# A change to a kernel

A Trainium2 kernel in raw Bass. Each change is traced through the code before it is run; then its result is given, and at the end why.

## The inputs

From the reference program:

~~~python
D_MODEL = 1024
BATCH = 1
SEQ = 1024
DEPTH = 1
DEC_BATCH = 8
DEC_SEQ = 16
PAST_LEN = 256
CHUNK = 64
HEAD_DIM = 64
D_MIX = D_MODEL
D_FOX = D_MIX // 4
H_FOX = D_FOX // HEAD_DIM
D_BAND = D_MIX // 4
H_BAND = D_BAND // HEAD_DIM
D_LRU = D_MIX // 2
LRU_BLOCKS = 8
LRU_BW = D_LRU // LRU_BLOCKS
LRU_CONV = 4
RGLRU_C = 8.0
BAND_PREV = 8
BAND_LEN = (BAND_PREV + 1) * CHUNK
BAND_KEEP = BAND_PREV * CHUNK
REL_CLIP = 128
N_REL = REL_CLIP + CHUNK
D_FF = 3 * D_MODEL
FFN_CONV = 3
FOX_QBLOCK = 128
RMS_EPS = 1e-6
NEG_INF = -1e30
ATTN_SCALE = HEAD_DIM ** -0.5
SPLIT_SIZES = (D_FOX, D_FOX, D_FOX, H_FOX, D_LRU, D_LRU, D_BAND, D_BAND, D_BAND)
N_IN = 3 * D_FOX + H_FOX + 2 * D_LRU + 3 * D_BAND
kernel_name = 'hybrid_streaming_encoder_step'
~~~

The reference program's inputs, by name, type and shape:

~~~text
x_prompt: float32 [1, 1024, 1024]
x_sample: float32 [8, 16, 1024]
cache_fox_k: float32 [1, 8, 256, 4, 64]
cache_fox_v: float32 [1, 8, 256, 4, 64]
cache_fox_logf: float32 [1, 8, 256, 4]
cache_band_k: float32 [1, 8, 256, 4, 64]
cache_band_v: float32 [1, 8, 256, 4, 64]
state_lru_h: float32 [1, 8, 512]
state_lru_conv: float32 [1, 8, 3, 512]
state_ffn_conv: float32 [1, 8, 2, 3072]
norm_g: float32 [1, 4, 1024]
w_in: float32 [1, 1024, 2564]
b_forget: float32 [1, 4]
lru_conv_w: float32 [1, 4, 512]
lru_conv_b: float32 [1, 512]
lru_wa: float32 [1, 8, 64, 64]
lru_ba: float32 [1, 512]
lru_wx: float32 [1, 8, 64, 64]
lru_bx: float32 [1, 512]
lru_lambda: float32 [1, 512]
rel_bias: float32 [1, 4, 192]
w_out: float32 [1, 1024, 1024]
w_up: float32 [1, 1024, 6144]
ffn_conv_w: float32 [1, 3, 3072]
ffn_conv_b: float32 [1, 3072]
w_down: float32 [1, 3072, 1024]
~~~

## The kernel

This version passes the check below. Parts that the changes do not touch are left out, as marked.

~~~python
from contextlib import ExitStack
import concourse.bass as bass
from concourse import mybir
F32 = mybir.dt.float32
F32R = mybir.dt.float32r
BF16 = mybir.dt.bfloat16
ALU = mybir.AluOpType
ACT = mybir.ActivationFunctionType
AX = mybir.AxisListType
P = 128
D = 1024
KD = D // P
SEQ = 1024
NPT = SEQ // P
NS, TS = 8, 16
T = SEQ + NS * TS
NT = T // P
CW = T // 3
PAST = 256
CHUNK, HD = 64, 64
H = 4
DH = H * HD
DL = 512
LT = DL // P
LCONV, FCONV = 4, 3
DFF = 3072
FT = DFF // P
FG = 2
NG = FT // FG
NREL = 192
BANDW = 640
EPS = 1e-6
QS = -(HD ** -0.5)
BIG = 1e30
START = 3e38
SK = PAST + TS
LH = LCONV - 1
LPAD = LH + SEQ + NS * (LH + TS)
LW = LPAD - LH
FH = FCONV - 1
FPAD = FH + SEQ + NS * (FH + TS)
FW = FPAD - FH
C_FQ, C_FK, C_FV, C_FA = 0, DH, 2 * DH, 3 * DH
C_X = 3 * DH + H
C_Y = C_X + DL
C_BQ = C_Y + DL
C_BK, C_BV = C_BQ + DH, C_BQ + 2 * DH
UNITS = [("x", C_X), ("x", C_X + 256), ("y", C_Y), ("y", C_Y + 256), ("fk", C_FK), ("fv", C_FV),
         ("bk", C_BK), ("bv", C_BV), ("fq", C_FQ), ("bq", C_BQ)]
KV = ("fk", "fv", "bk", "bv")
NU = len(UNITS)
MIX_OF_X = [0, 1, 6, 7]
def projection_outputs():
    outs = []
    for u, (kind, _) in enumerate(UNITS):
        first = {"x": 2 * u, "y": 2 * (u - 2)}.get(kind, 0)
        outs += [(kind, u, first + c) for c in range(3 if kind in KV else 2)]
    for j, after in enumerate(GATES_AFTER):
        at = outs.index(after) + 1
        outs[at:at] = [("gate_r", None, j), ("gate_i", None, j)]
    at = outs.index(("bv", 7, 2)) + 1
    outs[at:at] = [("fa", None, 0)]
    return outs
GATES_AFTER = [("y", 2, 1), ("fk", 4, 0), ("fv", 5, 1), ("bk", 6, 1)]
OUTS = projection_outputs()
NO = len(OUTS)
KV_OUTS = [n for n, out in enumerate(OUTS) if out[0] in KV]
def last_output(u):
    return max(n for n, o in enumerate(OUTS) if o[1] == u)
def attention_steps():
    fox = [("pf", h, i) for i in range(NPT) for h in range(H)]
    band = [("pb", h, i) for i in range(NPT) for h in range(H)]
    pairs = range(NS // 2)
    def with_keys(steps):
        n = len(steps) - 2 * len(pairs)
        mixed = [x for p in pairs for x in (("kt", p), steps[n + 2 * p], steps[n + 2 * p + 1])]
        return steps[:n] + mixed
    turns = {k: [(k, c) for c in range(3)] for k in ("kf", "kb")}
    return (turns["kf"] + fox[:20] + turns["kb"] + with_keys(fox[20:]) + [("sf", p) for p in pairs] + with_keys(band[:16]) + [("sb", p) for p in pairs]
            + band[16:])
STEPS = attention_steps()
NSTEP = len(STEPS)
REAL = [n for n, st in enumerate(STEPS) if st[0][0] != "k"]
COUNT = {n: r for r, n in enumerate(REAL)}
NREAL = len(REAL)
KEY_TURNS = [n for n, st in enumerate(STEPS) if st[0] == "kt"]
FIRST = {kind: min(n for n in REAL if STEPS[n][0] == kind) for kind in ("pf", "sf", "pb", "sb")}
LAST = {kind: max(n for n in REAL if STEPS[n][0] == kind) for kind in ("pf", "sf", "pb", "sb")}
REL_FILL_AT, SAMPLE_TABLES_AT, BAND_TABLES_AT = 9, 13, FIRST["sf"] - 12
OUT_SPLITS = [LAST["sb"] + 4 + 2 * q for q in range(6)]
def key_blocks(step):
    if step[0] == "pf":
        return 0, step[2] + 1
    first = max(0, step[2] - 4)
    return first, step[2] - first + 1
# ... lines 96 to 113 left out
STORES = stage_stores()
def stores_until(slot, s):
    return sum(len(STORES[q]) for q in range(s + 1) if q % 2 == slot)
def bank_of(q):
    return (6 + q) % 8
class Chain:
    def __init__(self, eng, sem):
        self.eng, self.sem, self.base, self.n = eng, sem, 0, 0
    def __call__(self, ins):
        self.n += 1
        ins.then_inc(self.sem, 1)
        self.eng.wait_ge(self.sem, self.base + self.n)
def encoder_step(nc, i, o):
    with ExitStack() as ctx:
        def sb(name, shape, dt=F32, stack=ctx):
            return stack.enter_context(nc.sbuf_tensor(name, shape, dt))
        def sem(name):
            return ctx.enter_context(nc.semaphore(name))
# ... lines 132 to 137 left out
        stat = sb("stat", [P, 320])
        logf = sb("logf", [P, NT, H])
        with ExitStack() as s:
            act_hi = sb("act_hi", [P, KD, T], F32R, s)
            act_lo = sb("act_lo", [P, KD, T], F32R, s)
# ... lines 143 to 158 left out
            w_hi = sb("w_hi", [P, 3, 2048], F32R, s)
            w_lo = sb("w_lo", [P, 3, 2048], F32R, s)
# ... lines 161 to 166 left out
        raw = sb("raw", [P, 2, 1024])
# ... lines 168 to 173 left out
            f_acc = sb("f_acc", [P, NT, D], F32, s)
# ... lines 175 to 202 left out
            x1 = sb("x1", [P, D], F32, s)
            y2 = sb("y2", [P, D], F32, s)
# ... lines 205 to 209 left out
        PS = ctx.enter_context(nc.psum_tensor("PS", [P, 8, 512], F32))
        x1_dram = nc.dram_tensor("x1_scratch", [T, D], F32, kind="Internal").ap()
        cum_dram = nc.dram_tensor("cum_scratch", [H, SEQ], F32, kind="Internal").ap()
        rel_dram = nc.dram_tensor("rel_scratch", [P, H * 384], F32, kind="Internal")
        kv_dram = {k + "_scr": nc.dram_tensor(k + "_scratch", [T, DH], F32, kind="Internal").ap() for k in ("bk", "bv")}
# ... lines 215 to 224 left out
        w_up = i["w_up"][0]
        w_down = i["w_down"][0]
        def rows_of(p_ap, s_ap, t):
            return p_ap[t * P:(t + 1) * P, :] if t < NPT else s_ap
        def tile_rows(ap, t0, n):
            return ap[t0 * P:(t0 + n) * P, :].rearrange("(c p) d -> p c d", p=P)
        def lru_const(k, j):
            return chan[:, 0, k * LT + j:k * LT + j + 1]
# ... lines 233 to 239 left out
        EPSC = 32
        RMIN, RSUM, RINV = 40, 42, 44
        SS1, SS2, SS3 = 48, 57, 66
        BF_ = 76
        BLK = 80
        TMP = 88
# ... lines 246 to 253 left out
        act_step = sem("act_step")
        dve_step = sem("dve_step")
# ... lines 256 to 260 left out
        lo_ready = sem("lo_ready")
        raw_loaded = [sem("raw_loaded0"), sem("raw_loaded1")]
        w_hi_ready = sem("w_hi_ready")
        w_lo_ready = sem("w_lo_ready")
# ... lines 265 to 313 left out
        mixed = sem("mixed")
# ... lines 315 to 317 left out
        y2_ready = sem("y2_ready")
        y2_turned = sem("y2_turned")
        x1_stored = sem("x1_stored")
        h2_hi = sem("h2_hi")
        h2_lo = sem("h2_lo")
        low_banks_free = sem("low_banks_free")
        high_banks_free = sem("high_banks_free")
        group_added = sem("group_added")
        gate_done = sem("gate_done")
        val_done = sem("val_done")
        gate_evac = sem("gate_evac")
# ... lines 329 to 334 left out
        added = sem("added")
# ... lines 336 to 341 left out
        stored = sem("stored")
        R_OUT = 2 * NU
        R_FFN = R_OUT + 8
        MIX_AHEAD = 3
        FIRST_SPLITS = (2, 3)
        def turned_x(t):
            b0 = 6 - 2 * (t % 2)
            return PS[:, b0:b0 + 2, :].rearrange("p b (k c) -> p (b k) c", c=P)
        block = ctx.enter_context(nc.Block())
        @block.sync
        def _(sp):
            for t in range(3):
                sp.dma_start(x_in[:, t, :], rows_of(xp, xs, t)).then_inc(x_loaded[t], 16)
                if t == 0:
                    sp.dma_start(gains[:, 0, :], i["norm_g"][0, 0:1, :].to_broadcast([P, D]))\
                      .then_inc(gain_loaded, 16)
            def load_half(r, dst, src):
                if r >= 2:
                    sp.wait_ge(w_lo_ready, r - 1)
                sp.dma_start(dst, src).then_inc(raw_loaded[r % 2], 16)
            def load_in(r):
                c0 = UNITS[r // 2][1]
                k0 = 4 * (r % 2)
                load_half(r, raw[:, r % 2, :].rearrange("p (k c) -> p k c", k=4),
                          w_in[k0 * P:(k0 + 4) * P, c0:c0 + 256].rearrange("(k p) c -> p k c", p=P))
            load_in(0)
            load_in(1)
            for t in range(3, NT):
                sp.wait_ge(y_ready, t - 2)
                sp.dma_start(x_in[:, t % 3, :], rows_of(xp, xs, t)).then_inc(x_loaded[t % 3], 16)
            for r in range(2, 2 * NU):
                load_in(r)
# ... lines 374 to 376 left out
            for q in range(8):
                r = R_OUT + q
                h, k0 = q // 4, 2 * (q % 4)
                load_half(r, raw[:, r % 2, :].rearrange("p (k c) -> p k c", k=2),
                          w_out[k0 * P:(k0 + 2) * P, h * 512:(h + 1) * 512].rearrange("(k p) c -> p k c", p=P))
            sp.wait_ge(y_ready, NT)
            for g in range(2):
                sp.dma_start(gains[:, g, :], i["norm_g"][0, 1 + g:2 + g, :].to_broadcast([P, D]))\
                  .then_inc(gain2_loaded, 16)
            for t in range(NT):
                if t == 0:
                    sp.wait_ge(att_out_used, NREAL)
                else:
                    sp.wait_ge(x1_ready, t)
                sp.dma_start(x_res[:, :], rows_of(xp, xs, t)).then_inc(res_loaded, 16)
            def load_group(g, r0):
                for c in range(FG):
                    for half in range(2):
                        r = 2 * c + half
                        sp.wait_ge(w_lo_ready, r0 + r - 1)
                        sp.dma_start(raw[:, r % 2, :].rearrange("p (k c) -> p k c", k=KD),
                                     w_up[:, bass.ds(g * (FG * P) + (half * DFF + c * P), P)]
                                     .rearrange("(k p) c -> p k c", p=P)).then_inc(raw_loaded[r % 2], 16)
                for k in range(FG):
                    sp.wait_ge(w_lo_ready, r0 + 4 + k - 1)
                    sp.dma_start(raw[:, k, :], w_down[bass.ds(g * (FG * P) + k * P, P), :])\
                      .then_inc(raw_loaded[k], 16)
            with sp.Fori(0, NG) as g:
                load_group(g, g * 6 + R_FFN)
            sp.wait_ge(y2_ready, NT)
            sp.dma_start(gains[:, 0, :], i["norm_g"][0, 3:4, :].to_broadcast([P, D])).then_inc(gain3_loaded, 16)
            sp.wait_ge(x1_stored, 16 * NT)
            sp.wait_ge(val_done, FT)
            sp.dma_start(x1_back[:, :, :], x1_dram.rearrange("(c p) d -> p c d", p=P)).then_inc(x1_loaded, 16)
            for t in range(NT):
                sp.wait_ge(y_final, t + 1)
                sp.dma_start(rows_of(yp, ys, t), f_acc[:, t, :]).then_inc(y_stored, 16)
            sp.wait_ge(y_stored, 16 * NT)
        @block.gpsimd
        def _(pool):
# ... lines 417 to 499 left out
            pool.wait_ge(rel_filled, 1)
            pool.dma_start(rel_dram.ap(), k_rows[:, 0:6, :].rearrange("p a b -> p (a b)")).then_inc(rel_stored, 16)
            pool.wait_ge(rel_stored, 16)
            pitch = H * 384
# ... lines 504 to 511 left out
            def load_cache_k(name):
                src = i[name][0].rearrange("b (k p) h d -> p b k (h d)", p=P)
                for half, dst in enumerate((cache_k_low, cache_k_high)):
                    pool.dma_start(dst[:, :, :, :], src[:, 4 * half:4 * half + 4]).then_inc(cache_k_loaded, 16)
            def load_cache_v(name):
                src = i[name][0].rearrange("b (k p) h d -> p b k (h d)", p=P)
                for half in range(2):
                    pool.dma_start(cache_v[:, 4 * half:4 * half + 4, :, :], src[:, 4 * half:4 * half + 4])\
                        .then_inc(cache_v_loaded, 16)
# ... lines 521 to 527 left out
            for t in range(NT):
                pool.wait_ge(x1_ready, t + 1)
                pool.dma_start(x1_dram[t * P:(t + 1) * P, :], x1[:, :]).then_inc(x1_stored, 16)
            pool.wait_ge(x1_loaded, 16)
            for t in range(NT):
                pool.wait_ge(f_normed, t + 1)
                pool.tensor_tensor(f_acc[:, t, :], f_acc[:, t, :], x1_back[:, t, :], ALU.add).then_inc(y_final, 1)
            pool.wait_ge(ffn_rows_ready, 6)
            pool.dma_start(o["ffn_conv_p"].rearrange("l b k c -> (l b k) c"), ffn_rows[0:FH, :]).then_inc(stored, 16)
# ... lines 537 to 539 left out
        def _(act):
            step = Chain(act, act_step)
            def norm_hi(t):
                act.wait_ge(x_turned, t + 1)
                act.activation(act_hi[:, :, t * P:(t + 1) * P], turned_x(t), ACT.Copy).then_inc(hi_ready, 1)
            def split_hi(r, dst):
                act.wait_ge(raw_loaded[r % 2], 16 * (r // 2 + 1))
                act.activation(dst, raw[:, r % 2, :], ACT.Copy).then_inc(w_hi_ready, 1)
            def split_unit_half(u, half):
                split_hi(2 * u + half, w_hi[:, u % 3, half * 1024:(half + 1) * 1024])
# ... lines 550 to 562 left out
            def split_unit(u):
                if u >= 3:
                    act.wait_ge(out_done, last_output(u - 3) + 1)
                for half in range(2):
                    split_unit_half(u, half)
            for u in range(1, 3):
                split_unit(u)
            act.wait_ge(fa_loaded, 16)
            act.activation(fa_hi[:, :, :], fa_raw[:, :, :], ACT.Copy).then_inc(fa_split, 1)
            staged = 0
            for n, (kind, u, j) in enumerate(OUTS):
                banks = PS[:, 3 * (n % 2):3 * (n % 2) + 3, :]
                if kind == "x":
                    act.wait_ge(out_done, n + 1)
                    act.activation(mix[:, MIX_OF_X[j], :].rearrange("p (b c) -> p b c", b=3), banks[:, :, 0:CW],
                                   ACT.Copy).then_inc(out_used, 1)
                    if j == 0:
                        act.wait_ge(chan_turned, 1)
# ... lines 581 to 612 left out
                elif kind in ("fq", "bq"):
# ... lines 614 to 617 left out
                    if kind == "fq" and j == 0:
                        act.wait_ge(state_turned, 1)
                        act.activation(state_rows[0:36, :], PS[0:36, 7, :], ACT.Copy).then_inc(rows_ready, 1)
                        act.wait_ge(fa_arg_ready, 1)
                        act.activation(stat[:, TMP + 72:TMP + 108], stat[:, TMP + 36:TMP + 72], ACT.Exp, scale=-1.0)\
# ... lines 623 to 630 left out
            def widths(n):
                st = STEPS[n]
                return SK if st[0][0] == "s" else P * key_blocks(st)[1]
            def turned_back(r):
                n = REAL[r]
                act.wait_ge(probs_turned, r + 1)
                if r >= 2:
                    act.wait_ge(att_out, r - 1)
                if r == 1:
                    act.wait_ge(stored, 16 * 6)
                w = 3 * P if STEPS[n][0][0] == "s" else widths(n)
                act.activation(probs_t[:, r % 2, 0:w], PS[:, 4:6, :].rearrange("p b c -> p (b c)")[:, 0:w], ACT.Copy)\
                   .then_inc(probs_t_ready, 1)
            def out_split(q):
                if q == 0:
                    act.wait_ge(att_out, COUNT[LAST["sb"]] + 1)
                split_hi(R_OUT + q, w_hi[:, q // 2, (q % 2) * 1024:(q % 2 + 1) * 1024])
            for r, n in enumerate(REAL):
                act.wait_ge(scores_used, n + 1)
                act.activation(probs[:, r % 2, 0:widths(n)], probs[:, r % 2, 0:widths(n)], ACT.Exp, scale=-1.0,
                               bias=stat[:, RMIN + r % 2:RMIN + r % 2 + 1],
                               accum_out=stat[:, RSUM + r % 2:RSUM + r % 2 + 1]).then_inc(exp_ready, 1)
                if r >= 1:
                    turned_back(r - 1)
# ... lines 655 to 658 left out
            def mix_hi(t):
                act.activation(act_hi[:, :, t * P:(t + 1) * P], mix[:, :, t * P:(t + 1) * P], ACT.Copy)\
                   .then_inc(hi_ready, 1)
            mix_hi(0)
            for q in (6, 7):
                split_hi(R_OUT + q, wx_hi[:, (q - 6) * 1024:(q - 5) * 1024])
            for t in range(1, MIX_AHEAD):
                mix_hi(t)
            def h2_half(t):
                act.wait_ge(y2_turned, t + 1)
                act.activation(act_hi[:, :, t * P:(t + 1) * P],
                               PS[:, 4:6, :].rearrange("p b (k c) -> p (b k) c", c=P), ACT.Copy).then_inc(h2_hi, 1)
            for t in range(NT):
                s0 = 2 * (t % 2)
                if t + MIX_AHEAD < NT:
                    mix_hi(t + MIX_AHEAD)
                act.wait_ge(mixed, t + 1)
                step(act.activation(PS[:, 6:8, :], PS[:, s0:s0 + 2, :], ACT.Square,
                                    accum_out=stat[:, SS1 + t:SS1 + t + 1]))
                act.activation(stat[:, SS1 + t:SS1 + t + 1], stat[:, SS1 + t:SS1 + t + 1], ACT.Sqrt, scale=1.0 / D,
                               bias=stat[:, EPSC:EPSC + 1]).then_inc(mix_sq, 1)
                act.wait_ge(x1_ready, t + 1)
                step(act.activation(PS[:, 6:8, :].rearrange("p b c -> p (b c)"), x1[:, :], ACT.Square,
                                    accum_out=stat[:, SS2 + t:SS2 + t + 1]))
                act.activation(stat[:, SS2 + t:SS2 + t + 1], stat[:, SS2 + t:SS2 + t + 1], ACT.Sqrt, scale=1.0 / D,
                               bias=stat[:, EPSC:EPSC + 1]).then_inc(x1_sq, 1)
                h2_half(t)
            def split_group_half(q, r0, k):
                act.wait_ge(raw_loaded[k % 2], q)
                act.activation(w_hi[:, k // 2, (k % 2) * 1024:(k % 2 + 1) * 1024], raw[:, k % 2, :], ACT.Copy)\
                   .then_inc(w_hi_ready, 1)
            def landed(g, k):
                return (g * 3 + (R_FFN // 2 + k // 2 + 1)) * 16
            act.wait_ge(mixed, NT)
            for k in range(6):
                split_group_half(landed(0, k), R_FFN, k)
            def ffn_tile(j, c):
                if c:
                    act.wait_ge(f_lo_ready, j)
                act.wait_ge(gate_done, j + 1)
                act.activation(gate_pad[:, FH:FH + 2 * CW].rearrange("p (b c) -> p b c", b=2), PS[:, 0:2, 0:CW],
                               ACT.Copy)
                act.activation(gate_pad[:, FH + 2 * CW:FH + SEQ], PS[:, 2, 0:SEQ - 2 * CW], ACT.Copy)
                act.activation(gate_pad[:, FH + SEQ:].rearrange("p (b c) -> p b c", b=NS)[:, :, FH:],
                               PS[:, 2, SEQ - 2 * CW:CW].rearrange("p (b c) -> p b c", b=NS), ACT.Copy)\
                   .then_inc(gate_evac, 1)
                act.wait_ge(fconv_ready, j + 1)
                act.activation(gate_conv[:, :], gate_conv[:, :], ACT.Gelu_apprx_tanh).then_inc(gelu_ready, 1)
            def ffn_hi(j, c):
                act.wait_ge(f_ready, j + 1)
                act.activation(f_hi[:, c, :], gate_pad[:, FH:FH + T], ACT.Copy).then_inc(f_hi_ready, 1)
            def ffn_group(g, more):
                for c in range(FG):
                    ffn_tile(g * FG + c, c)
                    ffn_hi(g * FG + c, c)
                    if more:
                        act.wait_ge(val_done, g * FG + (c + 1))
                        for half in range(2):
                            split_group_half(landed(g + 1, 2 * c + half), None, 2 * c + half)
                if more:
                    act.wait_ge(down_done, g * 18 + 18)
                    for k in range(4, 6):
                        split_group_half(landed(g + 1, k), None, k)
            with act.Fori(0, NG - 1) as g:
                ffn_group(g, True)
            ffn_group(NG - 1, False)
            def state_rows_out(c):
                act.wait_ge(ffn_turned, c + 1)
                act.activation(ffn_rows[:, c * 512:(c + 1) * 512], PS[0:18, bank_of(8 + c), :], ACT.Copy)\
                   .then_inc(ffn_rows_ready, 1)
            for t in range(NT):
                for c in range(6):
                    if t == (7 + c) // 2:
                        state_rows_out(c)
                act.wait_ge(added, 18 * NG + 2 * t + 2)
                step(act.activation(square3[:, :], f_acc[:, t, :], ACT.Square,
                                    accum_out=stat[:, SS3 + t:SS3 + t + 1]))
# ... lines 736 to 738 left out
        def _(dve):
            step = Chain(dve, dve_step)
            def subtract(out, a, hi):
                return dve.tensor_tensor(out, a, hi.bitcast(F32), ALU.subtract)
            def softplus_of_minus(out, z, e, n, tmp):
                q, q2, s = (stat[:, tmp + k * n:tmp + (k + 1) * n] for k in range(3))
                step(dve.tensor_scalar(q, e, 2.0, None, ALU.add))
                step(dve.reciprocal(q, q))
                step(dve.tensor_tensor(q, q, e, ALU.mult))
                step(dve.tensor_tensor(q2, q, q, ALU.mult))
                step(dve.tensor_scalar(s, q2, 1.0 / 17, None, ALU.mult))
                for k in (15, 13, 11, 9, 7, 5, 3):
                    step(dve.scalar_tensor_tensor(s, s, 1.0 / k, q2, ALU.add, ALU.mult))
                step(dve.scalar_tensor_tensor(s, s, 1.0, q, ALU.add, ALU.mult))
                step(dve.tensor_scalar(q, z, -1.0, 0.0, ALU.mult, ALU.max))
                return dve.scalar_tensor_tensor(out, s, 2.0, q, ALU.mult, ALU.add)
            def norm_lo(t):
                dve.wait_ge(hi_ready, t + 1)
                cols = slice(t * P, (t + 1) * P)
                subtract(act_lo[:, :, cols], turned_x(t), act_hi[:, :, cols]).then_inc(lo_ready, 1)
            def split_lo(r, hi, lo):
                dve.wait_ge(w_hi_ready, r + 1)
                subtract(lo, raw[:, r % 2, :], hi).then_inc(w_lo_ready, 1)
            def split_unit_half(u, half):
                cols = slice(half * 1024, (half + 1) * 1024)
                split_lo(2 * u + half, w_hi[:, u % 3, cols], w_lo[:, u % 3, cols])
# ... lines 765 to 778 left out
            def split_unit(u):
                for half in range(2):
                    split_unit_half(u, half)
# ... lines 782 to 857 left out
            def spread_queries(tile0):
                for h in range(H):
                    t, rows = h // 2, slice(64 * (h % 2), 64 * (h % 2) + 64)
                    last = dve.tensor_copy(q_blocks[rows, :, t, TS * h:TS * (h + 1)],
                                           mix[rows, tile0 + t, SEQ:T].rearrange("p (b c) -> p b c", b=NS))
                last.then_inc(q_blocks_ready, 1)
# ... lines 864 to 882 left out
            def fill_rel():
                dve.wait_ge(rel_loaded, 16)
                dve.memset(rel_rows[:, :, 127 + NREL:384], 0.0)
                dve.tensor_copy(rel_rows[:, :, 0:127], rel_rows[:, :, 127:128].to_broadcast([P, H, 127]))\
                   .then_inc(rel_filled, 1)
            def band_tables():
                dve.wait_ge(rel_skewed, 16 * (1 + 2 * H))
                step(dve.tensor_scalar(band_bias[:, :, BANDW - 256:], band_bias[:, :, BANDW - 256:], -1.0, None,
                                       ALU.mult))
                step(dve.tensor_copy(band_bias[:, :, 0:BANDW - 256],
                                     band_bias[:, :, BANDW - 256:BANDW - 255].to_broadcast([P, H, BANDW - 256])))
                dve.memset(band_bias[0:64, :, BANDW - CHUNK:], BIG)
                dve.memset(band_bias[64:P, :, 0:CHUNK], BIG)
                step(dve.tensor_scalar(band_bias_s[:, P:SK], band_bias_s[:, P:SK], -1.0, None, ALU.mult))
                step(dve.tensor_copy(band_bias_s[:, 0:P], band_bias_s[:, P:P + 1].to_broadcast([P, P])))
# ... lines 898 to 986 left out
            def mix_lo(t):
                cols = slice(t * P, (t + 1) * P)
                dve.wait_ge(hi_ready, NT + t + 1)
                subtract(act_lo[:, :, cols], mix[:, :, cols], act_hi[:, :, cols]).then_inc(lo_ready, 1)
            mix_lo(0)
            for q in (6, 7):
                half = slice((q - 6) * 1024, (q - 5) * 1024)
                split_lo(R_OUT + q, wx_hi[:, half], wx_lo[:, half])
            for t in range(1, MIX_AHEAD):
                mix_lo(t)
            dve.wait_ge(gain2_loaded, 32)
            for t in range(NT):
                if t + MIX_AHEAD < NT:
                    mix_lo(t + MIX_AHEAD)
                s0 = 2 * (t % 2)
                cols = slice(t * P, (t + 1) * P)
                dve.wait_ge(mix_sq, t + 1)
                inv = stat[:, SS1 + t:SS1 + t + 1]
                step(dve.reciprocal(inv, inv))
                if t >= 1:
                    dve.wait_ge(x1_stored, 16 * t)
                step(dve.scalar_tensor_tensor(x1[:, :], PS[:, s0:s0 + 2, :].rearrange("p b c -> p (b c)"), inv,
                                              gains[:, 0, :], ALU.mult, ALU.mult))
                dve.wait_ge(res_loaded, 16 * (t + 1))
                dve.tensor_tensor(x1[:, :], x1[:, :], x_res[:, :], ALU.add).then_inc(x1_ready, 1)
                dve.wait_ge(x1_sq, t + 1)
                inv = stat[:, SS2 + t:SS2 + t + 1]
                step(dve.reciprocal(inv, inv))
                dve.scalar_tensor_tensor(y2[:, :], x1[:, :], inv, gains[:, 1, :], ALU.mult, ALU.mult)\
                   .then_inc(y2_ready, 1)
                dve.wait_ge(h2_hi, t + 1)
                subtract(act_lo[:, :, cols], PS[:, 4:6, :].rearrange("p b (k c) -> p (b k) c", c=P), act_hi[:, :, cols])\
                    .then_inc(h2_lo, 1)
            dve.wait_ge(x1_stored, 16 * NT)
            dve.wait_ge(mixed, NT)
            for t in range(NT):
                for half in range(2):
                    dve.memset(f_acc[:, t, half * 512:(half + 1) * 512], 0.0).then_inc(added, 1)
            step(dve.memset(gate_pad[:, 0:FH], 0.0))
            def split_group_half(r, k):
                cols = slice((k % 2) * 1024, (k % 2 + 1) * 1024)
                dve.wait_ge(w_hi_ready, r + 1)
                subtract(w_lo[:, k // 2, cols], raw[:, k % 2, :], w_hi[:, k // 2, cols]).then_inc(w_lo_ready, 1)
            for k in range(6):
                split_group_half(R_FFN + k, k)
            fpitch = FH + TS
            pads = gate_pad[:, FH + SEQ:FPAD].rearrange("p (b c) -> p b c", b=NS)
            def ffn_tile(j, c):
                if c:
                    dve.wait_ge(f_lo_ready, j)
                dve.tensor_copy(pads[:, :, 0:FH], ffn_hist[:, :, :, bass.ds(j, 1)].rearrange("p b k a -> p b (k a)"))
                dve.wait_ge(gate_evac, j + 1)
                state = ffn_state[:, bass.ds(j, 1), :].rearrange("p a c -> p (a c)")
                dve.tensor_copy(state[:, 0:FH], gate_pad[:, SEQ:SEQ + FH])
                step(dve.tensor_copy(state[:, FH:].rearrange("p (b k) -> p b k", b=NS), pads[:, :, TS:]))
                step(dve.tensor_scalar(gate_conv[:, :], gate_pad[:, 0:FW], ffn_const[:, bass.ds(j, 1)],
                                       ffn_const[:, bass.ds(j + FCONV * FT, 1)], ALU.mult, ALU.add))
                step(dve.scalar_tensor_tensor(gate_conv[:, :], gate_pad[:, 1:1 + FW], ffn_const[:, bass.ds(j + FT, 1)],
                                              gate_conv[:, :], ALU.mult, ALU.add))
                dve.scalar_tensor_tensor(gate_conv[:, :], gate_pad[:, 2:2 + FW], ffn_const[:, bass.ds(j + 2 * FT, 1)],
                                         gate_conv[:, :], ALU.mult, ALU.add).then_inc(fconv_ready, 1)
                dve.wait_ge(val_done, j + 1)
                dve.wait_ge(gelu_ready, j + 1)
                dve.tensor_tensor(gate_pad[:, FH:FH + 2 * CW].rearrange("p (b c) -> p b c", b=2), PS[:, 3:5, 0:CW],
                                  gate_conv[:, 0:2 * CW].rearrange("p (b c) -> p b c", b=2), ALU.mult)
                dve.tensor_tensor(gate_pad[:, FH + 2 * CW:FH + SEQ], PS[:, 5, 0:SEQ - 2 * CW],
                                  gate_conv[:, 2 * CW:SEQ], ALU.mult)
                first = SEQ + FH
                dve.tensor_tensor(gate_pad[:, FH + SEQ:FH + T - TS].rearrange("p (b c) -> p b c", c=TS),
                                  PS[:, 5, SEQ - 2 * CW:CW - TS].rearrange("p (b c) -> p b c", c=TS),
                                  gate_conv[:, first:first + (NS - 1) * fpitch]
                                  .rearrange("p (b c) -> p b c", c=fpitch)[:, :, 0:TS], ALU.mult)
                dve.tensor_tensor(gate_pad[:, FH + T - TS:FH + T], PS[:, 5, CW - TS:CW],
                                  gate_conv[:, FW - TS:FW], ALU.mult).then_inc(f_ready, 1)
                dve.wait_ge(f_hi_ready, j + 1)
                subtract(f_lo[:, c, :], gate_pad[:, FH:FH + T], f_hi[:, c, :]).then_inc(f_lo_ready, 1)
            def add_output(g, q):
                dve.wait_ge(down_done, g * 18 + (q + 1))
                acc = f_acc[:, q // 2, (q % 2) * 512:(q % 2 + 1) * 512]
                dve.tensor_tensor(acc, acc, PS[:, bank_of(q), :], ALU.add).then_inc(added, 1)
            def ffn_tiles(g, more):
                for c in range(FG):
                    ffn_tile(g * FG + c, c)
                    if more:
                        for half in range(2):
                            split_group_half(g * 6 + (R_FFN + 6 + 2 * c + half), 2 * c + half)
# ... lines 1073 to 1084 left out
            def finish(t):
                dve.wait_ge(f_sq, t + 1)
                inv = stat[:, SS3 + t:SS3 + t + 1]
                step(dve.reciprocal(inv, inv))
                dve.scalar_tensor_tensor(f_acc[:, t, :], f_acc[:, t, :], inv, gains[:, 0, :],
                                         ALU.mult, ALU.mult).then_inc(f_normed, 1)
# ... lines 1091 to 1098 left out
        def _(pe):
            bank_cols = lambda b, w: PS[:, b, 0:w]
            def turn(out, in_, rows=P):
                return pe.transpose(out, in_, ident[0:rows, 0:rows])
            acts = (act_hi, act_lo)
            def channels_out(banks, w, width=P, chunks=range(3)):
                for n, (wp, ap) in enumerate(((0, 0), (0, 1), (1, 0))):
                    for k in range(KD):
                        for c in chunks:
                            last = pe.matmul(PS[0:width, banks + c, 0:CW], w(wp, k),
                                             acts[ap][:, k, c * CW:(c + 1) * CW],
                                             start=(n == 0 and k == 0), stop=(n == 2 and k == KD - 1))
                return last
            pe.wait_ge(consts_ready, 2)
            def turn_x(t):
                pe.wait_ge(y_ready, t + 1)
                if t >= 2:
                    pe.wait_ge(lo_ready, t - 1)
                for k in range(KD):
                    last = turn(turned_x(t)[:, k, :], y_in[:, t % 2, k * P:(k + 1) * P])
                last.then_inc(x_turned, 1)
            def first_output(j, c, last):
                pe.wait_ge(w_lo_ready, 2)
                pe.wait_ge(lo_ready, 3 * (c + 1))
                w0 = [w[:, 0, :].rearrange("p (k c) -> p k c", k=KD) for w in (w_hi, w_lo)]
                ins = channels_out(3 * j, lambda part, k: w0[part][:, k, j * P:(j + 1) * P], chunks=[c])
                if last:
                    ins.then_inc(out_done, 1)
# ... lines 1127 to 1256 left out
            def turn_probs(r):
                st, s = STEPS[REAL[r]], r % 2
                pe.wait_ge(probs_ready, r + 1)
                if r >= 1:
                    pe.wait_ge(probs_t_ready, r)
                blocks = (0, P, 512) if st[0][0] == "s" else [P * b for b in range(key_blocks(st)[1])]
                for b, c0 in enumerate(blocks):
                    last = turn(PS[:, 4 + b // 4, (b % 4) * P:(b % 4 + 1) * P], probs[:, s, c0:c0 + P])
                last.then_inc(probs_turned, 1)
# ... lines 1266 to 1313 left out
            def turn_y2(t):
                pe.wait_ge(y2_ready, t + 1)
                if t >= 1:
                    pe.wait_ge(h2_lo, t)
                for k in range(KD):
                    last = turn(PS[:, 4 + k // 4, (k % 4) * P:(k % 4 + 1) * P], y2[:, k * P:(k + 1) * P])
                last.then_inc(y2_turned, 1)
            def wout_tile(part, h, k):
                q = 2 * h + k // 4
                w = (w_hi, w_lo)[part][:, q, :] if q < 3 else (wx_hi, wx_lo)[part][:, :]
                return w[:, (k % 4) * 512:(k % 4 + 1) * 512]
            pe.wait_ge(att_out_used, NREAL)
            pe.wait_ge(w_lo_ready, R_OUT + 4)
            for t in range(NT):
                pe.wait_ge(lo_ready, NT + t + 1)
                if t >= 2:
                    pe.wait_ge(x1_ready, t - 1)
                for h in range(2):
                    if t == 0 and h == 1:
                        pe.wait_ge(w_lo_ready, R_OUT + 8)
                    for m, (ap, wp) in enumerate(((0, 0), (0, 1), (1, 0))):
                        for k in range(KD):
                            last = pe.matmul(PS[:, 2 * (t % 2) + h, :], acts[ap][:, k, t * P:(t + 1) * P],
                                             wout_tile(wp, h, k), start=(m == 0 and k == 0),
                                             stop=(m == 2 and k == KD - 1))
                last.then_inc(mixed, 1)
                if t >= 1:
                    turn_y2(t - 1)
            turn_y2(NT - 1)
            pe.wait_ge(h2_lo, NT)
            def down(g, q, ks):
                t, cols = q // 2, slice((q % 2) * 512, (q % 2 + 1) * 512)
                for k in ks:
                    for m, (fp, wp) in enumerate(((0, 0), (0, 1), (1, 0))):
                        w = (w_hi, w_lo)[wp][:, 2, :].rearrange("p (k c) -> p k c", k=FG)[:, k, cols]
                        last = pe.matmul(PS[:, bank_of(q), :], (f_hi, f_lo)[fp][:, k, t * P:(t + 1) * P], w,
                                         start=(k == 0 and m == 0), stop=(k == FG - 1 and m == 2))
                if ks[-1] == FG - 1:
                    last.then_inc(down_done, 1)
            def turn_states(c):
                pe.wait_ge(added, NG * 18 + (c + 1))
                for k in range(4):
                    last = turn(PS[0:18, bank_of(8 + c), k * P:(k + 1) * P], ffn_state[:, 4 * c + k, :])
                last.then_inc(ffn_turned, 1)
            def ffn_group(g, is_last):
                for c in range(FG):
                    j = g * FG + c
                    for half in range(2):
                        pe.wait_ge(w_lo_ready, g * 6 + (R_FFN + 2 * c + half + 1))
                        if c == 0:
                            pe.wait_ge(added, g * 18 + (13, 16)[half])
                        else:
                            pe.wait_ge((gate_evac, f_ready)[half], j)
                        w = [x[:, c, half * 1024:(half + 1) * 1024].rearrange("p (k c) -> p k c", k=KD)
                             for x in (w_hi, w_lo)]
                        channels_out(3 * half, lambda part, k: w[part][:, k, :])\
                            .then_inc((gate_done, val_done)[half], 1)
                pe.wait_ge(w_lo_ready, g * 6 + (R_FFN + 6))
                pe.wait_ge(f_lo_ready, g * FG + 1)
                pe.wait_ge(added, g * 18 + 18)
                for q in range(8):
                    if q == 2:
                        pe.wait_ge(gate_evac, g * FG + FG)
                    if q == 5:
                        pe.wait_ge(f_ready, g * FG + FG)
                    down(g, q, [0])
                pe.wait_ge(f_lo_ready, g * FG + FG)
                for q in range(8):
                    if is_last and q == 7:
                        turn_states(0)
                    down(g, q, [1])
                for q in range(8, 18):
                    if is_last and q - 7 < 6:
                        turn_states(q - 7)
                    if is_last and q - 8 < 6:
                        pe.wait_ge(ffn_rows_ready, q - 7)
                    pe.wait_ge(added, g * 18 + (18 + q - 7))
                    down(g, q, [0, 1])
            with pe.Fori(0, NG - 1) as g:
                ffn_group(g, False)
            ffn_group(NG - 1, True)
_NAMES = ["x_prompt", "x_sample", "cache_fox_k", "cache_fox_v", "cache_fox_logf", "cache_band_k", "cache_band_v",
          "state_lru_h", "state_lru_conv", "state_ffn_conv", "norm_g", "w_in", "b_forget", "lru_conv_w", "lru_conv_b",
          "lru_wa", "lru_ba", "lru_wx", "lru_bx", "lru_lambda", "rel_bias", "w_out", "w_up", "ffn_conv_w",
          "ffn_conv_b", "w_down"]
_KEEP = CHUNK * 8
_OUTPUTS = [("y_prompt", (1, SEQ, D)), ("y_sample", (NS, TS, D)),
# ... lines 1401 to 1408 left out
def kernel(**inputs):
# ... lines 1410 to 1414 left out
    for name in _NAMES:
        a = np.ascontiguousarray(inputs[name])
        arrays[f"in_{name}"] = a
        ins[name] = nc.dram_tensor(f"in_{name}", a.shape, mybir.dt.from_np(a.dtype), kind="ExternalInput").ap()
    for name, shape in _OUTPUTS:
        outs[name] = nc.dram_tensor(f"out_{name}", shape, F32, kind="ExternalOutput").ap()
# ... lines 1421 to 1424 left out
~~~

## The check

Each version is built for the chip and then run in the instruction-level simulator with its race detector on. The run must end, and the outputs must be finite and agree with the reference within bounds. A version can fail by a data race, a semaphore race, a deadlock, NaN or inf, wrong values, a read of memory that it has not written, or a refusal by the build. The simulator fills memory that was never written with NaN and refuses most reads of bytes that still belong to an earlier tile. The race detector takes semaphore waits and drains, with what follows from them, as order. Queue order serves between TensorE's matmuls and transposes, except in the row-tile case below; on another engine it does not order a compute instruction's write after an earlier compute instruction's read, whatever the distance. It also counts as data races, when nothing orders them, two engines on one PSUM bank and 32-partition quadrant, reads included; two matmuls from different row tiles of one tiling mode into one bank and quadrant; and two Pool instructions in which different Q7 cores both read or both write the same 16 partitions, the cores being counted from each operand's start partition. A wait on an engine's compute instruction covers its earlier compute instructions. Most reads of SBUF or PSUM bytes last written under another tensor's name are refused, padding included.

## Change 1, to the kernel above

~~~diff
--- before.py
+++ after.py
@@ -320,9 +320,7 @@
         x1_stored = sem("x1_stored")
         h2_hi = sem("h2_hi")
         h2_lo = sem("h2_lo")
-        low_banks_free = sem("low_banks_free")
-        high_banks_free = sem("high_banks_free")
-        group_added = sem("group_added")
+        low_half_mixed = sem("low_half_mixed")
         gate_done = sem("gate_done")
         val_done = sem("val_done")
         gate_evac = sem("gate_evac")
@@ -342,8 +340,11 @@
         stored = sem("stored")
         R_OUT = 2 * NU
         R_FFN = R_OUT + 8
+        ZERO_AT = 6
         MIX_AHEAD = 3
         FIRST_SPLITS = (2, 3)
+        def mixed_banks(t):
+            return 6 if t % 2 == 0 else 2
         def turned_x(t):
             b0 = 6 - 2 * (t % 2)
             return PS[:, b0:b0 + 2, :].rearrange("p b (k c) -> p (b k) c", c=P)
@@ -383,26 +384,28 @@
             for g in range(2):
                 sp.dma_start(gains[:, g, :], i["norm_g"][0, 1 + g:2 + g, :].to_broadcast([P, D]))\
                   .then_inc(gain2_loaded, 16)
+            def load_group_half(g, r0, k):
+                sp.wait_ge(w_lo_ready, r0 + k - 1)
+                if k < 2 * FG:
+                    sp.dma_start(raw[:, k % 2, :].rearrange("p (k c) -> p k c", k=KD),
+                                 w_up[:, bass.ds(g * (FG * P) + (k % 2 * DFF + k // 2 * P), P)]
+                                 .rearrange("(k p) c -> p k c", p=P)).then_inc(raw_loaded[k % 2], 16)
+                else:
+                    sp.dma_start(raw[:, k % 2, :], w_down[bass.ds(g * (FG * P) + (k - 2 * FG) * P, P), :])\
+                      .then_inc(raw_loaded[k % 2], 16)
+            for k in range(2):
+                load_group_half(0, R_FFN, k)
             for t in range(NT):
                 if t == 0:
                     sp.wait_ge(att_out_used, NREAL)
                 else:
                     sp.wait_ge(x1_ready, t)
                 sp.dma_start(x_res[:, :], rows_of(xp, xs, t)).then_inc(res_loaded, 16)
-            def load_group(g, r0):
-                for c in range(FG):
-                    for half in range(2):
-                        r = 2 * c + half
-                        sp.wait_ge(w_lo_ready, r0 + r - 1)
-                        sp.dma_start(raw[:, r % 2, :].rearrange("p (k c) -> p k c", k=KD),
-                                     w_up[:, bass.ds(g * (FG * P) + (half * DFF + c * P), P)]
-                                     .rearrange("(k p) c -> p k c", p=P)).then_inc(raw_loaded[r % 2], 16)
-                for k in range(FG):
-                    sp.wait_ge(w_lo_ready, r0 + 4 + k - 1)
-                    sp.dma_start(raw[:, k, :], w_down[bass.ds(g * (FG * P) + k * P, P), :])\
-                      .then_inc(raw_loaded[k], 16)
-            with sp.Fori(0, NG) as g:
-                load_group(g, g * 6 + R_FFN)
+            for k in range(2, 6):
+                load_group_half(0, R_FFN, k)
+            with sp.Fori(1, NG) as g:
+                for k in range(6):
+                    load_group_half(g, g * 6 + R_FFN, k)
             sp.wait_ge(y2_ready, NT)
             sp.dma_start(gains[:, 0, :], i["norm_g"][0, 3:4, :].to_broadcast([P, D])).then_inc(gain3_loaded, 16)
             sp.wait_ge(x1_stored, 16 * NT)
@@ -528,6 +531,10 @@
             for t in range(NT):
                 pool.wait_ge(x1_ready, t + 1)
                 pool.dma_start(x1_dram[t * P:(t + 1) * P, :], x1[:, :]).then_inc(x1_stored, 16)
+                if t == ZERO_AT:
+                    pool.wait_ge(lo_ready, 2 * NT)
+                    for q in range(2 * NT):
+                        pool.memset(f_acc[:, q // 2, (q % 2) * 512:(q % 2 + 1) * 512], 0.0).then_inc(added, 1)
             pool.wait_ge(x1_loaded, 16)
             for t in range(NT):
                 pool.wait_ge(f_normed, t + 1)
@@ -664,34 +671,42 @@
                 split_hi(R_OUT + q, wx_hi[:, (q - 6) * 1024:(q - 5) * 1024])
             for t in range(1, MIX_AHEAD):
                 mix_hi(t)
+            def split_group_half(q, k):
+                act.wait_ge(raw_loaded[k % 2], q)
+                act.activation(w_hi[:, k // 2, (k % 2) * 1024:(k % 2 + 1) * 1024], raw[:, k % 2, :], ACT.Copy)\
+                   .then_inc(w_hi_ready, 1)
+            def landed(g, k):
+                return (g * 3 + (R_FFN // 2 + k // 2 + 1)) * 16
             def h2_half(t):
                 act.wait_ge(y2_turned, t + 1)
                 act.activation(act_hi[:, :, t * P:(t + 1) * P],
                                PS[:, 4:6, :].rearrange("p b (k c) -> p (b k) c", c=P), ACT.Copy).then_inc(h2_hi, 1)
             for t in range(NT):
-                s0 = 2 * (t % 2)
+                s0 = mixed_banks(t)
                 if t + MIX_AHEAD < NT:
                     mix_hi(t + MIX_AHEAD)
+                if t == NT - 1:
+                    act.wait_ge(low_half_mixed, 1)
+                    for k in range(2):
+                        split_group_half(landed(0, k), k)
+                if t >= 1:
+                    act.wait_ge(x1_stored, 16 * t)
+                    act.wait_ge(y2_ready, t)
                 act.wait_ge(mixed, t + 1)
-                step(act.activation(PS[:, 6:8, :], PS[:, s0:s0 + 2, :], ACT.Square,
+                step(act.activation(x1[:, :], PS[:, s0:s0 + 2, :].rearrange("p b c -> p (b c)"), ACT.Square,
                                     accum_out=stat[:, SS1 + t:SS1 + t + 1]))
                 act.activation(stat[:, SS1 + t:SS1 + t + 1], stat[:, SS1 + t:SS1 + t + 1], ACT.Sqrt, scale=1.0 / D,
                                bias=stat[:, EPSC:EPSC + 1]).then_inc(mix_sq, 1)
+                if t >= 1:
+                    h2_half(t - 1)
                 act.wait_ge(x1_ready, t + 1)
-                step(act.activation(PS[:, 6:8, :].rearrange("p b c -> p (b c)"), x1[:, :], ACT.Square,
-                                    accum_out=stat[:, SS2 + t:SS2 + t + 1]))
+                step(act.activation(y2[:, :], x1[:, :], ACT.Square, accum_out=stat[:, SS2 + t:SS2 + t + 1]))
                 act.activation(stat[:, SS2 + t:SS2 + t + 1], stat[:, SS2 + t:SS2 + t + 1], ACT.Sqrt, scale=1.0 / D,
                                bias=stat[:, EPSC:EPSC + 1]).then_inc(x1_sq, 1)
-                h2_half(t)
-            def split_group_half(q, r0, k):
-                act.wait_ge(raw_loaded[k % 2], q)
-                act.activation(w_hi[:, k // 2, (k % 2) * 1024:(k % 2 + 1) * 1024], raw[:, k % 2, :], ACT.Copy)\
-                   .then_inc(w_hi_ready, 1)
-            def landed(g, k):
-                return (g * 3 + (R_FFN // 2 + k // 2 + 1)) * 16
-            act.wait_ge(mixed, NT)
-            for k in range(6):
-                split_group_half(landed(0, k), R_FFN, k)
+            h2_half(NT - 1)
+            for k in range(2, 6):
+                split_group_half(landed(0, k), k)
+            act.wait_ge(x1_stored, 16 * NT)
             def ffn_tile(j, c):
                 if c:
                     act.wait_ge(f_lo_ready, j)
@@ -714,11 +729,11 @@
                     if more:
                         act.wait_ge(val_done, g * FG + (c + 1))
                         for half in range(2):
-                            split_group_half(landed(g + 1, 2 * c + half), None, 2 * c + half)
+                            split_group_half(landed(g + 1, 2 * c + half), 2 * c + half)
                 if more:
                     act.wait_ge(down_done, g * 18 + 18)
                     for k in range(4, 6):
-                        split_group_half(landed(g + 1, k), None, k)
+                        split_group_half(landed(g + 1, k), k)
             with act.Fori(0, NG - 1) as g:
                 ffn_group(g, True)
             ffn_group(NG - 1, False)
@@ -995,40 +1010,42 @@
             for t in range(1, MIX_AHEAD):
                 mix_lo(t)
             dve.wait_ge(gain2_loaded, 32)
+            def split_group_half(r, k):
+                cols = slice((k % 2) * 1024, (k % 2 + 1) * 1024)
+                dve.wait_ge(w_hi_ready, r + 1)
+                subtract(w_lo[:, k // 2, cols], raw[:, k % 2, :], w_hi[:, k // 2, cols]).then_inc(w_lo_ready, 1)
+            def h2_lo_half(t):
+                cols = slice(t * P, (t + 1) * P)
+                dve.wait_ge(h2_hi, t + 1)
+                subtract(act_lo[:, :, cols], PS[:, 4:6, :].rearrange("p b (k c) -> p (b k) c", c=P), act_hi[:, :, cols])\
+                    .then_inc(h2_lo, 1)
             for t in range(NT):
                 if t + MIX_AHEAD < NT:
                     mix_lo(t + MIX_AHEAD)
-                s0 = 2 * (t % 2)
-                cols = slice(t * P, (t + 1) * P)
+                if t == NT - 1:
+                    for k in range(2):
+                        split_group_half(R_FFN + k, k)
+                s0 = mixed_banks(t)
                 dve.wait_ge(mix_sq, t + 1)
                 inv = stat[:, SS1 + t:SS1 + t + 1]
                 step(dve.reciprocal(inv, inv))
-                if t >= 1:
-                    dve.wait_ge(x1_stored, 16 * t)
                 step(dve.scalar_tensor_tensor(x1[:, :], PS[:, s0:s0 + 2, :].rearrange("p b c -> p (b c)"), inv,
                                               gains[:, 0, :], ALU.mult, ALU.mult))
                 dve.wait_ge(res_loaded, 16 * (t + 1))
                 dve.tensor_tensor(x1[:, :], x1[:, :], x_res[:, :], ALU.add).then_inc(x1_ready, 1)
+                if t >= 1:
+                    h2_lo_half(t - 1)
                 dve.wait_ge(x1_sq, t + 1)
                 inv = stat[:, SS2 + t:SS2 + t + 1]
                 step(dve.reciprocal(inv, inv))
                 dve.scalar_tensor_tensor(y2[:, :], x1[:, :], inv, gains[:, 1, :], ALU.mult, ALU.mult)\
                    .then_inc(y2_ready, 1)
-                dve.wait_ge(h2_hi, t + 1)
-                subtract(act_lo[:, :, cols], PS[:, 4:6, :].rearrange("p b (k c) -> p (b k) c", c=P), act_hi[:, :, cols])\
-                    .then_inc(h2_lo, 1)
+            h2_lo_half(NT - 1)
+            for k in range(2, 6):
+                split_group_half(R_FFN + k, k)
+            dve.wait_ge(added, 2 * NT)
             dve.wait_ge(x1_stored, 16 * NT)
-            dve.wait_ge(mixed, NT)
-            for t in range(NT):
-                for half in range(2):
-                    dve.memset(f_acc[:, t, half * 512:(half + 1) * 512], 0.0).then_inc(added, 1)
             step(dve.memset(gate_pad[:, 0:FH], 0.0))
-            def split_group_half(r, k):
-                cols = slice((k % 2) * 1024, (k % 2 + 1) * 1024)
-                dve.wait_ge(w_hi_ready, r + 1)
-                subtract(w_lo[:, k // 2, cols], raw[:, k % 2, :], w_hi[:, k // 2, cols]).then_inc(w_lo_ready, 1)
-            for k in range(6):
-                split_group_half(R_FFN + k, k)
             fpitch = FH + TS
             pads = gate_pad[:, FH + SEQ:FPAD].rearrange("p (b c) -> p b c", b=NS)
             def ffn_tile(j, c):
@@ -1333,14 +1350,27 @@
                         pe.wait_ge(w_lo_ready, R_OUT + 8)
                     for m, (ap, wp) in enumerate(((0, 0), (0, 1), (1, 0))):
                         for k in range(KD):
-                            last = pe.matmul(PS[:, 2 * (t % 2) + h, :], acts[ap][:, k, t * P:(t + 1) * P],
+                            last = pe.matmul(PS[:, mixed_banks(t) + h, :], acts[ap][:, k, t * P:(t + 1) * P],
                                              wout_tile(wp, h, k), start=(m == 0 and k == 0),
                                              stop=(m == 2 and k == KD - 1))
+                    if t == NT - 1 and h == 0:
+                        last.then_inc(low_half_mixed, 1)
                 last.then_inc(mixed, 1)
                 if t >= 1:
                     turn_y2(t - 1)
+            def up_product(c, half, chunks):
+                w = [x[:, c, half * 1024:(half + 1) * 1024].rearrange("p (k c) -> p k c", k=KD) for x in (w_hi, w_lo)]
+                return channels_out(3 * half, lambda part, k: w[part][:, k, :], chunks=chunks)
+            pe.wait_ge(h2_lo, 2 * NT // 3)
+            pe.wait_ge(w_lo_ready, R_FFN + 1)
+            up_product(0, 0, [0])
+            up_product(0, 0, [1])
             turn_y2(NT - 1)
+            pe.wait_ge(w_lo_ready, R_FFN + 2)
+            up_product(0, 1, [0])
             pe.wait_ge(h2_lo, NT)
+            up_product(0, 0, [2]).then_inc(gate_done, 1)
+            up_product(0, 1, [1, 2]).then_inc(val_done, 1)
             def down(g, q, ks):
                 t, cols = q // 2, slice((q % 2) * 512, (q % 2 + 1) * 512)
                 for k in ks:
@@ -1355,8 +1385,8 @@
                 for k in range(4):
                     last = turn(PS[0:18, bank_of(8 + c), k * P:(k + 1) * P], ffn_state[:, 4 * c + k, :])
                 last.then_inc(ffn_turned, 1)
-            def ffn_group(g, is_last):
-                for c in range(FG):
+            def ffn_group(g, tiles, is_last):
+                for c in tiles:
                     j = g * FG + c
                     for half in range(2):
                         pe.wait_ge(w_lo_ready, g * 6 + (R_FFN + 2 * c + half + 1))
@@ -1364,10 +1394,7 @@
                             pe.wait_ge(added, g * 18 + (13, 16)[half])
                         else:
                             pe.wait_ge((gate_evac, f_ready)[half], j)
-                        w = [x[:, c, half * 1024:(half + 1) * 1024].rearrange("p (k c) -> p k c", k=KD)
-                             for x in (w_hi, w_lo)]
-                        channels_out(3 * half, lambda part, k: w[part][:, k, :])\
-                            .then_inc((gate_done, val_done)[half], 1)
+                        up_product(c, half, range(3)).then_inc((gate_done, val_done)[half], 1)
                 pe.wait_ge(w_lo_ready, g * 6 + (R_FFN + 6))
                 pe.wait_ge(f_lo_ready, g * FG + 1)
                 pe.wait_ge(added, g * 18 + 18)
@@ -1389,9 +1416,10 @@
                         pe.wait_ge(ffn_rows_ready, q - 7)
                     pe.wait_ge(added, g * 18 + (18 + q - 7))
                     down(g, q, [0, 1])
-            with pe.Fori(0, NG - 1) as g:
-                ffn_group(g, False)
-            ffn_group(NG - 1, True)
+            ffn_group(0, range(1, FG), False)
+            with pe.Fori(1, NG - 1) as g:
+                ffn_group(g, range(FG), False)
+            ffn_group(NG - 1, range(FG), True)
 _NAMES = ["x_prompt", "x_sample", "cache_fox_k", "cache_fox_v", "cache_fox_logf", "cache_band_k", "cache_band_v",
           "state_lru_h", "state_lru_conv", "state_ffn_conv", "norm_g", "w_in", "b_forget", "lru_conv_w", "lru_conv_b",
           "lru_wa", "lru_ba", "lru_wx", "lru_bx", "lru_lambda", "rel_bias", "w_out", "w_up", "ffn_conv_w",
~~~

### Trace

1. The hunks, in diff order.
- Semaphores: three dropped, `low_half_mixed` added.
- `ZERO_AT = 6`; `mixed_banks(t)` gives banks 6,7 for even t and 2,3 for odd t.
- SP: group 0 halves k=0,1 load into `raw` before the `x_res` loads, k=2..5 after; the Fori starts at 1.
- Pool: 18 memsets of `f_acc` after the t=6 store, incrementing `added`.
- ACT: the squares write to `x1` and `y2` instead of banks 6,7; `h2_half` lags one tile; halves 0,1 are split at t=8; there is a wait on `x1_stored`.
- DVE: `h2_lo_half` lags; early splits; its memsets are replaced by a wait on `added`.
- PE: new mixed banks; the first up products are pulled around `turn_y2(NT-1)`; group 0 runs only c=1 in `ffn_group`.

2. Constants: NT=9, NU=10, R_OUT=20, R_FFN=28, CW=384, FG=2, NG=12, FT=24.

3. SP loads. k=0 waits `w_lo_ready` 27, so raw slot 0 (r=26) is consumed. k=1 waits 28, so r=27 is consumed. Does SP block `x_res` for ever? Count 28 comes from DVE's split of q=7, which precedes DVE's loop and needs ACT's `split_hi` for q=7, also before ACT's loop. Neither needs `res_loaded`. k=2..5 wait 29..32, reached by DVE's splits of group halves 0..3; the first two occur in its t=8 trip. For g=1 the waits run from 33, the old formula. Slices: k=3 gives column offset DFF+P, the same as c=1, half=1. `landed(0,0)`=15*16, and 14 loads came before on that slot; `landed(0,2)`=256, `landed(0,4)`=272. These agree.

4. Mixed banks. t=0 writes banks 6,7 after `att_out_used` NREAL, and t=1 writes 2,3. The attention code for these banks is partly left out, but the old code also wrote 6,7 (from ACT, behind `mixed` 1) and 2,3 with no further wait on attention. t=2 rewrites 6,7 after `x1_ready` 1. That increment follows DVE's read of tile 0's banks, which follows `mix_sq` 1, after ACT's square. t=8 waits `x1_ready` 7, covering tile 6 in banks 6,7. ACT no longer writes 6,7 as scratch, so no engine meets PE there.

5. `x1` as scratch. At trip t ACT overwrites `x1`. Earlier accesses: Pool's DMA t-1 (closed by `x1_stored` 16t), DVE's read for `y2` (closed by `y2_ready` t), and ACT's own square read of t-1 (closed by `step`). DVE writes `x1` after `mix_sq` t+1. DVE's own removed wait on `x1_stored` therefore arrives through ACT. The next DMA on `x1_stored` is issued only after `x1_ready` t+1, which needs 16t, so two DMAs never fill one count.

6. `y2` as scratch. Could ACT overwrite `y2` before PE has turned tile t-1? ACT runs `h2_half(t-1)` first, which waits `y2_turned` t, so PE's reads are complete. DVE overwrites `y2` after `x1_sq` t+1. For t=0, ACT's first writes to these bytes follow `mixed` 1, and PE passed `w_lo_ready` 28 and `lo_ready` 10 before that. Those cover DVE's earlier work and the waits it had passed, so older tenants are ordered as they were for DVE's former first write.

7. Does the lagged order cycle? Trip t=1: ACT needs `x1_stored` 16, `y2_ready` 1, `mixed` 2, then gives `mix_sq` 2 and waits `y2_turned` 1. PE gives that after `mixed` 2, with `y2_ready` 1. ACT gives `h2_hi` 1; DVE gives `x1_ready` 2, then takes `h2_hi` 1. A middle trip, t=5: `turn_y2(4)` waits `h2_lo` 4, which DVE gives in its t=4 trip after `x1_ready` 5. Trip t=8: ACT waits `low_half_mixed`. PE reaches it after `turn_y2(6)`, which needs `y2_ready` 7 and `h2_lo` 6, both from trips up to 7. DVE waits `w_hi_ready` 29 and 30, which ACT gives before its square. `turn_y2(7)` waits `h2_lo` 7, given in DVE's t=7 trip. No cycle is present.

8. Early weight split. Halves 0,1 write `w_hi[:, 0, :]` while PE may still run t=8, h=1. `wout_tile` for h=1 uses q=2 (slot 2) and q=3 (`wx`). Slot 0 is read only by h=0, k=0..3, and `low_half_mixed` is on the last h=0 matmul. DVE's `w_lo` slot 0 follows through `w_hi_ready`. Halves 4,5 overwrite slot 2 after ACT has passed `mixed` 9.

9. Early up products. `2 * NT // 3` is 6. Chunk 0 reads tiles 0..2, chunk 1 reads tiles 3..5, and `h2_lo` 6 covers both, `act_hi` included through `h2_hi`. Banks 0,1 have had no user since attention. `up_product(0, 1, [0])` writes bank 3, last mixed at t=7; `turn_y2(8)` waited `y2_ready` 9, after both readers. Chunk 2 in bank 2 and chunks 1,2 in banks 4,5 come after `h2_lo` 9, hence after the last turned reads. Each bank gets its own start. PE matmuls complete in order, so one increment each for `gate_done` and `val_done` suffices, and the totals remain 24. Group 0's c=1 then waits `w_lo_ready` 31 and 32, `gate_evac` 1 and `f_ready` 1, as before.

10. Does losing PE's wait on `added` 13 expose `gate_pad`? It formerly ordered ACT's first evacuation after DVE's `x1_stored` wait. ACT now has `act.wait_ge(x1_stored, 16 * NT)` itself, and `gate_done` 1 follows `h2_lo` 9, covering DVE's last reads of `x1` and `x_res` and PE's turns of `y2`. DVE keeps its own store wait before `memset(gate_pad...)`. Its removed `mixed` wait is implied by `h2_hi` 9, through `y2_turned` 9.

11. Pool memsets: SBUF fp32, starting at partition 0, legal for Pool. `added` reaches 18 from Pool, and DVE's first increment follows its wait for 18, so increments do not mix. PE's `added` 18 before `down` still holds. Pool waits `lo_ready` 18, which is `mix_lo(8)` in DVE's t=5 trip; all readings of `mix` are then over. The next store is only delayed.

12. Does `f_acc` share bytes with anything live at that point, such as `x1`, `x_res` or `wx_hi`? The allocation lines are left out. `mix`, used as 8 by T, and `f_acc` both need 36,864 bytes per partition, which fits the chosen wait. The old `x1_stored` wait is also explained by `gate_pad`. Nothing printed shows a clash.

13. DVE reads `f_acc` after `added` 18, and Pool's final adds follow `f_normed`. Dropped semaphore names do not appear in any printed use.

14. Weighing: each printed place closes. The riskiest new access is Pool's early memset of `f_acc`, closed for `mix` by `pool.wait_ge(lo_ready, 2 * NT)`; its other neighbours are unseen. Next is the `x1` scratch write, closed by `act.wait_ge(x1_stored, 16 * t)`. The forecast is a pass.

Verdict before the run: it passes the check (chance of passing: 83 in 100).

### Result

The version passed the check.

## Why change 1 passed

A near version failed with a data race:

~~~text
RaceCondition: Single-core race (core 0)
WRITE(x1) without proper synchronization with prior op READ(x1) which is DVE instruction #650, but this WRITE is only synchronized with DVE instructions through #648.
Prior Instruction I-2410 : DVE TensorScalarPtr wait:S[dve_step]>=176 out=[dt.float32@y2_set:[[1024, 128], [1, 1024]]] in=[dt.float32@x1_set:[[1024, 128], [1, 1024]], dt.float32@stat_set+57:[[320, 128], [1, 1]], dt.float32@gains_set+1024:[[2048, 128], [1, 1024]]] op0=AluOpType.mult reverse0=False op1=AluOpType.mult reverse1=False apply_transpose=False is_tensor_scalar_addr=False is_scalar_tensor_tensor=True is_tensor_tensor_scan=False negate_second_output=False  update:S[y2_ready]++1
[cut]
~~~

From that version to this one:

~~~diff
--- before.py
+++ after.py
@@ -692,4 +692,5 @@
                 if t >= 1:
                     act.wait_ge(x1_stored, 16 * t)
+                    act.wait_ge(y2_ready, t)
                 act.wait_ge(mixed, t + 1)
                 step(act.activation(x1[:, :], PS[:, s0:s0 + 2, :].rearrange("p b c -> p (b c)"), ACT.Square,
@@ -706,4 +707,5 @@
             for k in range(2, 6):
                 split_group_half(landed(0, k), k)
+            act.wait_ge(x1_stored, 16 * NT)
             def ffn_tile(j, c):
                 if c:
~~~

The change makes ACT use `x1` as scratch for the first square, so each trip from t=1 overwrites bytes that DVE reads when it forms `y2` from the previous tile. `act.wait_ge(y2_ready, t)` keeps this right, because DVE increments `y2_ready` on exactly that reading instruction.

In the loop the near version lacked only that wait; it also lacked `act.wait_ge(x1_stored, 16 * NT)` after the loop, which the message does not concern. Its message names the DVE instruction #650. The operands `stat_set+57`, which is SS2 + 0, and `gains_set+1024` make it tile 0's `y2` product, so the unordered WRITE is likely ACT's square at t=1. That write was covered only through DVE #648, which is likely the add that gives `x1_ready` 1. ACT had waited for that count in trip 0.

The other waits do not reach the read. `x1_stored` 16 covers Pool's DMA, which follows `x1_ready` 1. `mixed` 2 is incremented before PE enters `turn_y2(0)`, so it carries no `y2_ready` 1. With the wait, the read of tile t-1 is complete before each overwrite.

DVE's removed `x1_stored` wait still holds through ACT, because `mix_sq` t+1 follows it. The rule, from the stated check and the message, is that a write needs a wait covering the last read of the same bytes on another engine.

On a chip. No chip run of this version is shown, and a pass in the simulator leaves that open.

The trace in hindsight. The forecast was right. Step 5 decided it: it lists DVE's read for `y2` apart from Pool's DMA and closes it with `y2_ready` t.

Step 14 is false where it calls the `x1` scratch write "closed by `act.wait_ge(x1_stored, 16 * t)`". That line stood in the near version, which raced; DVE's read is closed by `act.wait_ge(y2_ready, t)`.

Step 12 rested on left-out allocation lines, and step 4 rested partly on left-out attention lines. The pass settles both doubts for the simulator: the early memset of `f_acc` hits no live bytes, and banks 6,7 are free at t=0.

To carry over. A wait for the producer, or for a DMA that also reads the buffer and was issued behind the producer's increment alone, does not cover a second compute reader.
